# A change to a kernel

A Trainium2 kernel in raw Bass. Each change is traced through the code before it is run; then its result is given, and at the end why.

## The inputs

From the reference program:

~~~python
D_MODEL = 1024
BATCH = 1
SEQ = 512
DEPTH = 2
HEAD_DIM = 64
ATTN_HQ = 8
ATTN_HKV = 2
ATTN_GROUP = ATTN_HQ // ATTN_HKV
WINDOW = 128
ATTN_BLOCK = 128
ROT_DIM = HEAD_DIM // 4
ROPE_THETA = 500000.0
DN_H = 4
DN_DK = 64
DN_DV = 64
DN_CONV = 4
DN_CHUNK = 64
CV_GROUPS = 4
CV_C = CV_GROUPS * HEAD_DIM
CV_K = 31
ATTN_QW = ATTN_HQ * HEAD_DIM
ATTN_KVW = ATTN_HKV * HEAD_DIM
DN_KW = DN_H * DN_DK
DN_VW = DN_H * DN_DV
D_MIX = ATTN_QW + DN_VW + CV_C
IN_SIZES = (ATTN_QW, ATTN_KVW, ATTN_KVW, DN_KW, DN_KW, DN_VW, DN_H, DN_H, DN_VW, 2 * CV_C)
N_IN = ATTN_QW + 2 * ATTN_KVW + 2 * DN_KW + 2 * DN_VW + 2 * DN_H + 2 * CV_C
D_FF = 2816
N_EXPERTS = 8
TOP_K = 2
D_FF_EXPERT = 1024
N_DENSE = (DEPTH + 1) // 2
N_MOE = DEPTH // 2
EPS = 1e-6
kernel_name = 'hymba_style_swa_deltanet_conformer_moe_adaln'
~~~

The reference program's inputs, by name, type and shape:

~~~text
x: float32 [1, 512, 1024]
c: float32 [1, 1024]
positions: int32 [1, 512]
ada_w: float32 [2, 2, 1024, 3072]
ada_b: float32 [2, 2, 3072]
norm_mix_g: float32 [2, 1024]
norm_ffn_g: float32 [2, 1024]
w_in: float32 [2, 1024, 2312]
attn_sinks: float32 [2, 8]
dn_conv_w: float32 [2, 4, 768]
dn_a_log: float32 [2, 4]
dn_dt_bias: float32 [2, 4]
dn_norm_g: float32 [2, 64]
cv_dw_w: float32 [2, 31, 256]
cv_dw_b: float32 [2, 256]
cv_ln_g: float32 [2, 256]
cv_ln_b: float32 [2, 256]
w_out: float32 [2, 1024, 1024]
ffn_w_gate: float32 [1, 1024, 2816]
ffn_w_up: float32 [1, 1024, 2816]
ffn_w_down: float32 [1, 2816, 1024]
router_w: float32 [1, 1024, 8]
router_b: float32 [1, 8]
moe_w_gate: float32 [1, 8, 1024, 1024]
moe_w_up: float32 [1, 8, 1024, 1024]
moe_w_down: float32 [1, 8, 1024, 1024]
final_norm_g: float32 [1024]
~~~

## The kernel

This version passes the check below. Parts that the changes do not touch are left out, as marked.

~~~python
import numpy as np
import concourse.bass as bass
from concourse import mybir
from contextlib import ExitStack
F32 = mybir.dt.float32
F32R = mybir.dt.float32r
I32 = mybir.dt.int32
ALU = mybir.AluOpType
ACT = mybir.ActivationFunctionType
AX = mybir.AxisListType
P = 128
D = 1024
S = 512
DC = D // P
# ... lines 15 to 22 left out
D_FF = 2816
FC = D_FF // P
NE = 8
FE = 1024 // P
N_IN_TILES = 18
EPS = 1e-6
NEG = -1.0e30
Q0, K0, V0, DQ, DK, DV, DZ, CA, CB = 0, 4, 5, 6, 8, 10, 12, 14, 16
C_COLS = {}
_at = 0
# ... lines 33 to 39 stand in the diff
P_COLS = {}
_at = 0
for _n, _w in (("adab", 96), ("ng", 4 * DC), ("fg", DC), ("c", DC), ("wba", DEPTH * DC * 8), ("dtb", DEPTH),
# ... lines 43 to 47 left out
N_PAR = _at
T_IN = [0, 70 + 16]
T_OUT = [18, 70 + 16 + 18]
# ... lines 51 to 64 stand in the diff
        lo, hi = C_COLS[name]
        c[:a.shape[0], lo:hi] = a.reshape(a.shape[0], hi - lo)
    p = np.arange(P)
# ... lines 68 to 90 left out
    put("reset", np.tile((np.arange(S) % 64 != 0) * 1.0, (P, 1)))
# ... lines 92 to 100 left out
    put("invf", np.where(d < ROT, inv[d % (ROT // 2)], 0.0)[:, None])
    put("rotm", (d < ROT)[:, None] * 1.0)
    put("nrotm", (d >= ROT)[:, None] * 1.0)
# ... lines 104 to 111 stand in the diff
            return stack.enter_context(nc.sbuf_tensor(name, [P] + shape, dt))
        sems = {}
        def sem(name):
            if name not in sems:
                sems[name] = ctx.enter_context(nc.semaphore(name))
            return sems[name]
# ... lines 118 to 120 left out
        hhi = sb("hhi", [DC, S], F32R)
        hlo = sb("hlo", [DC, S], F32R)
# ... lines 123 to 125 left out
        mod = sb("mod", [96])
        sclg = sb("sclg", [4, DC])
        small = sb("small", [256])
        cosb = sb("cosb", [S])
        sinb = sb("sinb", [S])
        rstd = sb("rstd", [S])
        with ExitStack() as room:
            scr = sb("scr", [17 * 1024], stack=room)
            proj = sb("proj", [N_IN_TILES, S], stack=room)
# ... lines 135 to 140 left out
        with ExitStack() as room:
            ghi = sb("ghi", [FC, S], F32R, stack=room)
            glo = sb("glo", [FC, S], F32R, stack=room)
# ... lines 144 to 154 stand in the diff
            lo, hi = C_COLS[name]
            return cst[0:rows, lo:hi]
        def PR(name, n=0, w=1, rows=P):
# ... lines 158 to 188 left out
        ROTT = unit(6, 3)[:, 0:5 * S].rearrange("p (c s) -> p c s", c=5)
# ... lines 190 to 195 left out
        def _(sp):
            sp.dma_start(cst[:], consts).then_inc(sem("inputs_in"), 16)
            sp.dma_start(par[:], params).then_inc(sem("inputs_in"), 16)
            sp.dma_start(x[:], xT.rearrange("(c p) s -> p c s", p=P)).then_inc(sem("inputs_in"), 16)
            sp.dma_start(posi[:], pos.partition_broadcast(P)).then_inc(sem("inputs_in"), 16)
            def load_ada(i, j, first=False):
                if not first:
                    sp.wait_ge(sem("ada_acc"), 4 * i + j - 3)
# ... lines 204 to 207 left out
            for j in range(2):
                sp.dma_start(raw[:, j, 0:DC * P], w8[j, :, :]).then_inc(sem(f"tile_in{j}"), 16)
# ... lines 210 to 212 left out
            def load_tile(src, n, slot, g, width):
                sp.wait_ge(sem("lo_ready"), g - 1)
                sp.dma_start(raw[:, slot, 0:width], src[bass.ds(n, 1), :, :].rearrange("a p n -> p (a n)"))\
                    .then_inc(sem(f"tile_in{slot}"), 16)
            with sp.Fori(1, T_DN0 // 2) as i:
                for j in range(2):
                    load_tile(w8, 2 * i + j, j, 2 * i + j, DC * P)
# ... lines 220 to 228 stand in the diff
        @block.gpsimd
# ... lines 230 to 235 stand in the diff
            with pe.Fori(0, 12) as i:
                for j in range(4):
                    pe.wait_ge(sem("ada_acc"), 4 * i + j + 1)
# ... lines 239 to 247 left out
            def tile(g, slot, b, rhs_hi, rhs_lo, k0, kn, start, stop):
                pe.wait_ge(sem("lo_ready"), g + 1)
                n = 0
                for k in range(kn):
                    w_hi = whi[:, slot, k * P:(k + 1) * P]
                    w_lo = wlo[:, slot, k * P:(k + 1) * P]
                    for a, r in ((w_hi, rhs_hi), (w_hi, rhs_lo), (w_lo, rhs_hi)):
                        ins = pe.matmul(ps[:, b, :], a, r[:, k0 + k, :], start=(start and n == 0),
                                        stop=(stop and n == 3 * kn - 1))
                        n += 1
                ins.then_inc(sem("tile_done"), 1)
            def pairs(iters, g0, u0, rhs_hi, rhs_lo, base=0, ubase=0, hidden=None):
                with pe.Fori(0, iters) as i:
                    for j in range(2):
                        if hidden is not None and j == 0:
                            pe.wait_ge(sem("glo_ready"), hidden)
                        pe.wait_ge(sem(f"bank_free{j}"), u0 + ubase + i)
                        tile(g0 + base + 2 * i + j, j, j, rhs_hi, rhs_lo, 0, DC, True, True)
            def h_ready(s):
                pe.wait_ge(sem("h_ready"), 8 * s + 8)
            for layer in range(DEPTH):
# ... lines 269 to 391 left out
                for n in range(2):
                    ins = pe.matmul(ps[:, 3, :], C("ones"), proj[:, CB + n, :], start=(n == 0), stop=(n == 1))
                ins.then_inc(sem("cvar_done"), 1)
# ... lines 395 to 402 stand in the diff
                        for j in range(2):
                            pe.wait_ge(sem(f"bank_free{j}"), U_DN0 + i)
                            for half in range(2):
# ... lines 406 to 427 stand in the diff
            count = {}
            def mark(ins, name, n=1):
                count[name] = count.get(name, 0) + n
                ins.then_inc(sem(name), 1)
                act.wait_ge(sem(name), count[name])
            def split(slot, g, use, width=DC * P):
                act.wait_ge(sem(f"tile_in{slot}"), use)
                if not (isinstance(g, int) and g < 2):
                    act.wait_ge(sem("tile_done"), g - 1)
                act.activation(whi[:, slot, 0:width], raw[:, slot, 0:width], ACT.Copy).then_inc(sem("hi_ready"), 1)
# ... lines 438 to 444 stand in the diff
                act.wait_ge(sem("ssum_ready"), s + 1)
                act.activation(rstd[:], ps[:, 2, :], ACT.Sqrt, scale=1.0 / D, bias=C("eps")).then_inc(sem("rms_ready"), 1)
                if s == 4:
                    return
                for k in range(DC):
# ... lines 450 to 456 stand in the diff
            act.activation(sinb[:], ang[:, 2, :], ACT.Sin).then_inc(sem("sincos"), 1)
            act.activation(cosb[:], ang[:, 3, :], ACT.Sin).then_inc(sem("sincos"), 1)
# ... lines 459 to 461 left out
            for layer in range(DEPTH):
                v = layer + 1
                norm(2 * layer)
                g0 = T_IN[layer]
                with act.Fori(0, 9) as i:
                    for j in range(2):
                        split(j, g0 + 2 * i + j + 2, 16 * i + 8 * g0 + 32)
                        act.wait_ge(sem("tile_done"), g0 + 2 * i + j + 1)
                        act.activation(proj[:, bass.ds(2 * i + j, 1), :], ps[:, j:j + 1, :], ACT.Copy)\
                            .then_inc(sem(f"bank_free{j}"), 1)
                for j in range(2):
                    act.wait_ge(sem(f"bank_free{j}"), U_IN[layer] + 9)
                for n in range(4):
# ... lines 475 to 485 left out
                    for a in range(2):
# ... lines 487 to 489 left out
                        act.activation(PT[:, :, lo // P:2, :],
                                       ps[:, 4:6, :].rearrange("p b (c k q) -> p (b c) k q", c=2, k=2)[:, :, lo // P:2, :],
                                       ACT.Copy).then_inc(sem("pt_ready"), 1)
# ... lines 493 to 500 left out
                act.activation(unit(11, 2)[:, 0:1024], ps[:, 2:4, :].rearrange("p b n -> p (b n)"), ACT.Sqrt,
                               scale=64.0, bias=C("eps64"))
                act.activation(unit(11, 2)[:, 1024:2048], ps[:, 4:6, :].rearrange("p b n -> p (b n)"), ACT.Sqrt,
                               bias=C("eps")).then_inc(sem("dn_norm_ready"), 1)
# ... lines 505 to 520 left out
                act.activation(UC, ps[:, 0:2, :].rearrange("p b n -> p (b n)"), ACT.Copy).then_inc(sem("uc_ready"), 1)
# ... lines 522 to 524 left out
                act.activation(unit(10), ps[:, 0:2, :].rearrange("p b n -> p (b n)"), ACT.Sqrt, scale=1.0 / 64,
                               bias=C("eps")).then_inc(sem("orms_ready"), 1)
                act.wait_ge(sem("cxc_ready"), v)
                act.activation(proj[:, CB:CB + 2, :], proj[:, 6:8, :], ACT.Square).then_inc(sem("csq_ready"), 1)
                act.wait_ge(sem("cvar_done"), v)
                act.activation(rstd[:], ps[:, 3, :], ACT.Sqrt, scale=1.0 / 256, bias=C("eps")).then_inc(sem("crms_ready"), 1)
                act.wait_ge(sem("cn_ready"), v)
                for n in range(2):
                    mark(act.activation(proj[:, 6 + n, :], proj[:, 6 + n, :], ACT.Silu,
                                        scale=PR("lng", layer * 2 + n), bias=PR("lnb", layer * 2 + n)), "cy_ready")
                act.wait_ge(sem("yd_ready"), v)
                act.activation(hhi[:], proj[:, 0:8, :], ACT.Copy).then_inc(sem("yhi_ready"), 1)
                g0 = T_OUT[layer]
# ... lines 538 to 541 left out
                def gate_up(g0, k0, u0, off=0, uoff=0):
                    def step(i, j, width):
                        split(j, g0 + off + 2 * i + j + 2, 16 * i + 8 * (g0 + off) + 32, width)
                    def one(i, width):
                        step(i, 0, width)
                        act.wait_ge(sem("tile_done"), g0 + off + 2 * i + 1)
# ... lines 548 to 557 stand in the diff
                    one = gate_up(T_GU0, 0, U_GU0)
                    with act.Fori(0, FC - 1) as i:
                        one(i, DC * P)
                    with act.Fori(FC - 1, FC) as i:
                        one(i, KD * P)
                    with act.Fori(0, 7) as i:
                        for j in range(2):
                            split(j, T_DN0 + 2 * i + j + 2, 16 * i + 8 * T_DN0 + 32, KD * P)
# ... lines 566 to 580 stand in the diff
            count = {}
            here = [0]
            def link(ins):
                here[0] += 1
                ins.then_inc(sem("dve_step"), 1)
                dve.wait_ge(sem("dve_step"), here[0])
            def mark(ins, name):
                count[name] = count.get(name, 0) + 1
                ins.then_inc(sem(name), 1)
                dve.wait_ge(sem(name), count[name])
            def tt(out, a, b, op=ALU.mult):
                return dve.tensor_tensor(out, a, b, op)
            def stt(out, a, s, b, op0=ALU.mult, op1=ALU.add):
                return dve.scalar_tensor_tensor(out=out, in0=a, scalar=s, in1=b, op0=op0, op1=op1)
            def split(slot, g, width=DC * P):
                dve.wait_ge(sem("hi_ready"), g + 1)
                dve.tensor_tensor(wlo[:, slot, 0:width], raw[:, slot, 0:width], whi[:, slot, 0:width].bitcast(F32),
                                  ALU.subtract).then_inc(sem("lo_ready"), 1)
            def norm(s):
                dve.wait_ge(sem("rms_ready"), s + 1)
                link(dve.reciprocal(rstd[:], rstd[:]))
                if s == 4:
                    for k in range(DC):
                        stt(h[:, k, :], x[:, k, :], PR("fg", k), rstd[:], ALU.mult, ALU.mult).then_inc(sem("out_ready"), 1)
# ... lines 605 to 610 stand in the diff
            dve.wait_ge(sem("inputs_in"), 64)
            two_pi = 2 * np.pi
            c1 = 6.28125
            c2 = float(np.float32(np.round((two_pi - c1) * 2 ** 17) / 2 ** 17))
# ... lines 615 to 660 left out
            for layer in range(DEPTH):
                v = layer + 1
                norm(2 * layer)
                g0 = T_IN[layer]
                with dve.Fori(0, 9) as i:
                    for j in range(2):
                        split(j, g0 + 2 * i + j + 2)
# ... lines 668 to 676 stand in the diff
                for n in range(4):
                    lo = P if n == 0 else 0
                    w = 256 - lo
# ... lines 680 to 698 left out
                for n in range(6):
                    o = unit(0, 3)[:, n * S:(n + 1) * S]
                    src = proj[:, DQ + n, :]
                    w = lambda k: PR("dconv", (layer * 6 + n) * 4 + k)
                    link(dve.tensor_scalar(o, src, w(3), None, ALU.mult))
                    for k in (2, 1, 0):
                        d = 3 - k
                        if (n, k) == (5, 0):
                            stt(o[:, d:], src[:, :S - d], w(k), o[:, d:]).then_inc(sem("dconv_done"), 1)
# ... lines 708 to 714 left out
                def taps(m):
                    for _ in range(min(m, len(tap_list))):
                        d, n = tap_list.pop(0)
                        o = proj[:, 6 + n, :]
                        src = proj[:, CA + n, :]
# ... lines 720 to 821 left out
                def residual(n, j, done, gate, uses):
                    dve.wait_ge(sem("tile_done"), done)
                    dve.wait_ge(sem(f"bank_free{j}"), uses)
                    stt(x[:, bass.ds(n, 1), :], ps[:, j:j + 1, :], mod[:, bass.ds(n + gate, 1)], x[:, bass.ds(n, 1), :])\
                        .then_inc(sem(f"bank_free{j}"), 1)
                g0 = T_OUT[layer]
                with dve.Fori(0, 4) as i:
                    for j in range(2):
                        split(j, g0 + 2 * i + j + 2)
                        residual(2 * i + j, j, g0 + 2 * i + j + 1, layer * 48 + 16, U_OUT[layer] + i)
# ... lines 832 to 849 stand in the diff
                if layer == 0:
                    with dve.Fori(0, FC - 1) as i:
# ... lines 852 to 863 left out
                    for j in range(2):
                        dve.wait_ge(sem(f"bank_free{j}"), X_USES[2])
                else:
                    def slot(n):
                        return logit[:, n * 32:(n + 1) * 32].rearrange("p (t e) -> p t e", t=4)
                    def four(n):
                        return small[:, 204 + 4 * n:208 + 4 * n]
                    def wide(ap):
                        return ap.unsqueeze(2).broadcast_to([P, 4, NE])
# ... lines 873 to 875 left out
                    for n, (src, hot) in enumerate(((0, 3), (4, 5))):
# ... lines 877 to 879 left out
                        link(dve.tensor_reduce(four(3), slot(1), AX.X, ALU.max))
                        link(tt(slot(hot), slot(1), wide(four(3)), ALU.is_equal))
# ... lines 882 to 911 stand in the diff
def _tiles(w):
    k, n = w.shape
    return w.reshape(k // P, P, n // P, P).transpose(2, 1, 0, 3).reshape(n // P, P, k)
def kernel(**inputs):
# ... lines 916 to 922 left out
    tiles = []
    for layer in range(DEPTH):
        tiles.append(_tiles(a["w_in"][layer][:, in_cols]))
        tiles.append(_tiles(a["w_out"][layer][out_rows]))
# ... lines 927 to 938 stand in the diff
    params = np.zeros((P, N_PAR), np.float32)
    def put(name, v):
        lo, hi = P_COLS[name]
        params[:v.shape[0], lo:hi] = v.reshape(v.shape[0], hi - lo)
# ... lines 943 to 952 left out
    put("dng", np.tile(a["dn_norm_g"].T, (2, 1)))
    put("cconv", a["cv_dw_w"].reshape(DEPTH, CV_K, 2, P).transpose(3, 0, 2, 1))
    for name, key in (("cb", "cv_dw_b"), ("lng", "cv_ln_g"), ("lnb", "cv_ln_b")):
        put(name, a[key].reshape(DEPTH, 2, P).transpose(2, 0, 1))
    put("rw", a["router_w"][0].reshape(DC, P, NE).transpose(1, 0, 2))
# ... lines 958 to 964 stand in the diff
    args = [nc.dram_tensor(f"in_{k}", v.shape, mybir.dt.from_np(v.dtype), kind="ExternalInput").ap()
            for k, v in arrays.items()]
# ... lines 967 to 970 left out
~~~

## The check

Each version is built for the chip and then run in the instruction-level simulator with its race detector on. The run must end, and the outputs must be finite and agree with the reference within bounds. A version can fail by a data race, a semaphore race, a deadlock, NaN or inf, wrong values, a read of memory that it has not written, or a refusal by the build. The simulator fills memory that was never written with NaN and refuses most reads of bytes that still belong to an earlier tile.

## Change 1, to the kernel above

~~~diff
--- before.py
+++ after.py
@@ -33,7 +33,7 @@
 for _n, _w in (("ident", 128), ("ones", 128), ("bones", 128), ("rot", 128), ("istk", 64), ("amask", 256),
                ("mincT", 64), ("bd", 128), ("lev", 6 * 128), ("lev1c", 64), ("reset", 512),
                ("selb", 256), ("selg", 256), ("invf", 1), ("rotm", 1), ("nrotm", 1),
-               ("eps", 1), ("eps64", 1), ("rank", 8)):
+               ("eps", 1), ("eps64", 1), ("rank", 8), ("before", 128), ("iota", 128), ("part", 1), ("blocks", 16 * 8)):
     C_COLS[_n] = (_at, _at + _w)
     _at += _w
 N_CONST = _at
@@ -51,14 +51,18 @@
 T_GU0 = 26
 T_DN0 = 70
 T_MOE = 70 + 16 + 26
-T_END = T_MOE + NE * 24
+NB = 2 * S // P + NE - 1
+NT = 24
+NUN = NT // 2
+UNITS = [("g", 0, 0), ("g", 0, 4), ("u", 0, 0), ("u", 0, 4), ("g", 1, 0), ("g", 1, 4), ("u", 1, 0), ("u", 1, 4),
+         ("d", 0, 0), ("d", 1, 0), ("d", 0, 4), ("d", 1, 4)]
 KD = FC // 2
 U_IN = [1, 1 + 9 + 4 + 22 + 4]
 U_OUT = [1 + 9, U_IN[1] + 9]
 U_GU0 = U_OUT[0] + 4
 U_DN0 = U_GU0 + 22
 U_MOE = U_OUT[1] + 4
-X_USES = [1, U_GU0, U_IN[1], U_MOE, U_MOE + NE * 12]
+X_USES = [1, U_GU0, U_IN[1], U_MOE]
 def constants():
     c = np.zeros((P, N_CONST), np.float32)
     def put(name, a):
@@ -104,8 +108,12 @@
     put("eps", np.full((P, 1), EPS))
     put("eps64", np.full((P, 1), 64 * EPS))
     put("rank", np.tile(8.0 - np.arange(8), (P, 1)))
+    put("before", (p[:, None] < p[None, :]) * 1.0)
+    put("iota", np.tile(p * 1.0, (P, 1)))
+    put("part", p[:, None] * 1.0)
+    put("blocks", np.tile(np.repeat(np.arange(16.0), 8), (P, 1)))
     return c
-def trunk(nc, xT, consts, params, pos, ada, w8, w11, outT):
+def trunk(nc, xT, consts, params, pos, ada, w8, w11, wm, outT):
     ctx = ExitStack()
     with ctx:
         def sb(name, shape, dt=F32, stack=ctx):
@@ -144,11 +152,28 @@
             sg = sb("sg", [S], stack=room)
             gt = sb("gt", [S], stack=room)
         with ExitStack() as room:
-            sb("experts_hidden", [FE, S], stack=room)
-            comb = sb("comb", [NE, S], stack=room)
-            combt = sb("combt", [S], stack=room)
-            combm = sb("combm", [S], stack=room)
-            logit = sb("logit", [4 * NE * 8], stack=room)
+            rawm = sb("rawm", [3, 4 * S], stack=room)
+            whm = sb("whm", [4, 2 * S], F32R, stack=room)
+            wlm = sb("wlm", [4, 2 * S], F32R, stack=room)
+            xgh = sb("xgh", [DC, P], F32R, stack=room)
+            xgl = sb("xgl", [DC, P], F32R, stack=room)
+            hih = sb("hih", [FE, P], F32R, stack=room)
+            hil = sb("hil", [FE, P], F32R, stack=room)
+            yh = sb("yh", [D], F32R, stack=room)
+            yl = sb("yl", [D], F32R, stack=room)
+            sgm = sb("sgm", [2, S], stack=room)
+            tm = sb("tm", [2, S], stack=room)
+            bc = sb("bc", [4, S], stack=room)
+            G = sb("G", [4, P], F32R, stack=room)
+            SC = sb("SC", [S], F32R, stack=room)
+            junk = sb("junk", [S], stack=room)
+            logit = sb("logit", [8 * 32], stack=room)
+            rt = sb("rt", [96], stack=room)
+            ebi = sb("ebi", [16], I32, stack=room)
+        def rawm_tile(t):
+            return rawm[:, t // 2 % 3, (t % 2) * 1024:(t % 2) * 1024 + 1024]
+        def lo_counts(t):
+            return (t + 1) - (t + 1) // 3, (t + 1) // 3
         h = scr[:, 0:DC * S].rearrange("p (c s) -> p c s", c=DC)
         ps = ctx.enter_context(nc.psum_tensor("ps", [P, 8, 512], F32))
         def C(name, rows=P):
@@ -220,9 +245,31 @@
             with sp.Fori(0, 8) as i:
                 for j in range(2):
                     load_tile(w11, 2 * i + j, j, 2 * i + j + T_DN0, KD * P)
-            with sp.Fori(0, (T_END + 2 - T_DN0 - 16) // 2) as i:
+            with sp.Fori(0, (T_MOE + 2 - T_DN0 - 16) // 2) as i:
                 for j in range(2):
                     load_tile(w8, 2 * i + j + T_DN0, j, 2 * i + j + T_DN0 + 16, DC * P)
+            sp.wait_ge(sem("htok_lo"), 4)
+            def load_unit(b, expert, u, first=False):
+                at = expert * NUN + u
+                if not isinstance(at, int):
+                    at = sp.snap(at, min_val=0, max_val=NE * NUN - 1)
+                if not first:
+                    back, t = (0, 2 * (u - 3) + 1) if u >= 3 else (1, 2 * (u + NUN - 3) + 1)
+                    nd, npool = lo_counts(t)
+                    sp.wait_ge(sem("lom_dve"), 16 * b + nd - 16 * back)
+                    sp.wait_ge(sem("lom_pool"), 8 * b + npool - 8 * back)
+                sp.dma_start(rawm[:, u % 3, :], wm[bass.ds(at, 1), :, :].rearrange("a p n -> p (a n)"))\
+                    .then_inc(sem(f"unit_in{u % 3}"), 16)
+            sp.wait_ge(sem("eb_ready"), 1)
+            first = sp.value_load(ebi[0:1, 0:1], min_val=0, max_val=NE - 1)
+            for u in range(NUN):
+                load_unit(0, first, u, u < 3)
+            with sp.Fori(1, NB) as b:
+                expert = sp.value_load(ebi[0:1, bass.ds(b, 1)], min_val=0, max_val=NE - 1)
+                for u in range(NUN):
+                    load_unit(b, expert, u)
+            for u in range(2):
+                load_unit(NB, 0, u)
             sp.wait_ge(sem("out_ready"), DC)
             sp.dma_start(outT.rearrange("(c p) s -> p c s", p=P), h).then_inc(sem("stored"), 16)
             sp.wait_ge(sem("stored"), 16)
@@ -230,6 +277,16 @@
         def _(pool):
             for name in ("bank_free0", "bank_free1", "glo_ready"):
                 pool.sem_inc(sem(name), 1)
+            pool.sem_inc(sem("tilem_done"), 4)
+            pool.sem_inc(sem("xm_done"), DC)
+            def low(b, t):
+                pool.wait_ge(sem("him_ready"), NT * b + t + 1)
+                pool.tensor_tensor(wlm[:, t % 4, :], rawm_tile(t), whm[:, t % 4, :].bitcast(F32), ALU.subtract)\
+                    .then_inc(sem("lom_pool"), 1)
+            with pool.Fori(0, NB) as b:
+                for t in range(2, NT, 3):
+                    low(b, t)
+            low(NB, 2)
         @block.tensor
         def _(pe):
             pe.wait_ge(sem("inputs_in"), 64)
@@ -395,8 +452,8 @@
                 pe.wait_ge(sem("ylo_ready"), v)
                 pairs(4, T_OUT[layer], U_OUT[layer], hhi, hlo)
                 squares(2 * layer + 1)
-                h_ready(2 * layer + 1)
                 if layer == 0:
+                    h_ready(1)
                     pairs(FC, T_GU0, U_GU0, hhi, hlo)
                     pe.wait_ge(sem("glo_ready"), 1 + FC)
                     with pe.Fori(0, 4) as i:
@@ -406,22 +463,95 @@
                                 tile(T_DN0 + 4 * i + 2 * j + half, half, j, ghi, glo, half * KD, KD,
                                      half == 0, half == 1)
                 else:
+                    pe.wait_ge(sem("hs_ready"), 4 * DC)
                     for t in range(4):
                         for k in range(DC):
                             ins = pe.matmul(ps[:, 3, t * NE:(t + 1) * NE], h[:, k, t * P:(t + 1) * P],
                                             PR("rw", k * NE, NE), start=(k == 0), stop=(k == DC - 1))
                     ins.then_inc(sem("logits_done"), 1)
-                    pe.wait_ge(sem("combine_ready"), 1)
-                    for t in range(4):
-                        ins = pe.transpose(ps[0:NE, 4, t * P:(t + 1) * P], logit[:, 64 + t * NE:64 + (t + 1) * NE], C("ident"))
-                    ins.then_inc(sem("combt_done"), 1)
-                    for e in range(NE):
-                        pe.wait_ge(sem("combm_ready"), e + 1)
-                        pe.matmul(ps[:, 5, :], C("ones", NE), combm[0:NE, :], start=True, stop=True)\
-                            .then_inc(sem("comb_done"), 1)
-                    with pe.Fori(0, NE) as e:
-                        pairs(FE, T_MOE, U_MOE, hhi, hlo, 24 * e, 12 * e)
-                        pairs(4, T_MOE + 16, U_MOE + 8, ghi, glo, 24 * e, 12 * e, 1 + FC + FE + FE * e)
+                    for c in range(4):
+                        if c >= 2:
+                            pe.wait_ge(sem("htok_lo"), c - 1)
+                        for k in range(DC):
+                            ins = pe.transpose(ps[:, 6 * (c % 2) + k // 4, (k % 4) * P:(k % 4) * P + P],
+                                               h[:, k, c * P:(c + 1) * P], C("ident"))
+                        ins.then_inc(sem("htok_done"), 1)
+                    pe.wait_ge(sem("sel_ready"), 1)
+                    sel = logit[:, 224:256]
+                    for c in range(4):
+                        for c2 in range(c + 1):
+                            pe.matmul(ps[:, 4, c * NE:(c + 1) * NE], C("before") if c2 == c else C("ones"),
+                                      sel[:, c2 * NE:(c2 + 1) * NE], start=(c2 == 0), stop=(c2 == c))
+                    for c in range(4):
+                        ins = pe.matmul(ps[:, 5, 0:NE], C("ones"), sel[:, c * NE:(c + 1) * NE], start=(c == 0), stop=(c == 3))
+                    ins.then_inc(sem("ranks_done"), 1)
+                    for q in range(4):
+                        pe.wait_ge(sem("diag_ready"), q + 1)
+                        if q:
+                            pe.wait_ge(sem("bc_ready"), q)
+                        pe.matmul(ps[:, 2, :], C("ones"), junk[:], start=True, stop=True).then_inc(sem("bc_done"), 1)
+                    def gather(b):
+                        pe.wait_ge(sem("G_ready"), 1 + b)
+                        for half, part in ((0, hhi), (2, hlo)):
+                            tok = part[:].rearrange("p c s -> p (c s)").rearrange("p (c d) -> p c d", c=4)
+                            for k in range(DC):
+                                for c in range(4):
+                                    ins = pe.matmul(ps[:, half + k // 4, (k % 4) * P:(k % 4) * P + P],
+                                                    tok[:, c, k * P:(k + 1) * P], G[:, c, :], start=(c == 0), stop=(c == 3))
+                            ins.then_inc(sem("gather_done"), 1)
+                    def scatter(chunks, b):
+                        for n in chunks:
+                            if n >= 4:
+                                pe.wait_ge(sem("xm_done"), DC * b + DC + n - 3)
+                            pe.matmul(ps[:, 4 + n % 4, :], yh[:, n * P:(n + 1) * P], SC[:], start=True, stop=False)
+                            pe.matmul(ps[:, 4 + n % 4, :], yl[:, n * P:(n + 1) * P], SC[:], start=False, stop=True)\
+                                .then_inc(sem("scatter_done"), 1)
+                    def turn(b, half):
+                        pe.wait_ge(sem("tm_ready"), 2 * b + half + 1)
+                        for q in range(4):
+                            ins = pe.transpose(ps[:, 4 + half, q * P:(q + 1) * P], tm[:, half, q * P:(q + 1) * P], C("ident"))
+                        ins.then_inc(sem("turn_done"), 1)
+                    pe.wait_ge(sem("htok_lo"), 4)
+                    gather(0)
+                    with pe.Fori(0, NB) as b:
+                        for t in range(NT):
+                            what, half, k0 = UNITS[t // 2]
+                            k0 += 2 * (t % 2)
+                            if t == 0:
+                                pe.wait_ge(sem("xgl_ready"), b + 1)
+                            if t == 4:
+                                pe.wait_ge(sem("y_ready"), b + 1)
+                                pe.wait_ge(sem("SC_ready"), b + 1)
+                                scatter(range(0, 4), b)
+                            if t == 8:
+                                scatter(range(4, 8), b)
+                            if t == 12:
+                                pe.wait_ge(sem("xm_done"), DC * b + 2 * DC)
+                                turn(b, 0)
+                            if t == 16:
+                                pe.wait_ge(sem("hil_ready"), 2 * b + 1)
+                            if t == 20:
+                                turn(b, 1)
+                                gather(b + 1)
+                                pe.wait_ge(sem("hil_ready"), 2 * b + 2)
+                            nd, npool = lo_counts(t)
+                            if t % 3 == 2:
+                                pe.wait_ge(sem("lom_pool"), 8 * b + npool)
+                            else:
+                                pe.wait_ge(sem("lom_dve"), 16 * b + nd)
+                            bank = {"g": 2 * half, "u": 2 * half + 1, "d": 6 + half}[what]
+                            ah, al = (hih, hil) if what == "d" else (xgh, xgl)
+                            for q in range(2):
+                                k = k0 + q
+                                w_hi = whm[:, t % 4, q * S:(q + 1) * S]
+                                w_lo = wlm[:, t % 4, q * S:(q + 1) * S]
+                                pe.matmul(ps[:, bank, :], ah[:, k, :], w_hi, start=(k == 0), stop=False)
+                                pe.matmul(ps[:, bank, :], ah[:, k, :], w_lo, start=False, stop=False)
+                                ins = pe.matmul(ps[:, bank, :], al[:, k, :], w_hi, start=False, stop=(k == DC - 1))
+                            ins.then_inc(sem("tilem_done"), 1)
+                    pe.wait_ge(sem("y_ready"), NB + 1)
+                    pe.wait_ge(sem("SC_ready"), NB + 1)
+                    scatter(range(DC), NB)
             squares(4)
         @block.scalar
         def _(act):
@@ -438,7 +568,9 @@
             def use_of(g_half):
                 return 16 * g_half + 16
             def norm(s):
-                if s:
+                if s == 4:
+                    act.wait_ge(sem("xm_done"), DC * (NB + 2))
+                elif s:
                     for j in range(2):
                         act.wait_ge(sem(f"bank_free{j}"), X_USES[s])
                 act.activation(h, x[:], ACT.Square).then_inc(sem("sq_ready"), 1)
@@ -450,7 +582,8 @@
                     act.wait_ge(sem("hn_ready"), 8 * s + k + 1)
                     mark(act.activation(h[:, k, :], h[:, k, :], ACT.Identity, scale=sclg[:, s, k:k + 1],
                                         bias=mod[:, s * 24 + k:s * 24 + k + 1]), "hs_ready")
-                    act.activation(hhi[:, k, :], h[:, k, :], ACT.Copy).then_inc(sem("hhi_ready"), 1)
+                    if s < 3:
+                        act.activation(hhi[:, k, :], h[:, k, :], ACT.Copy).then_inc(sem("hhi_ready"), 1)
             act.wait_ge(sem("inputs_in"), 64)
             act.activation(cact[:, 0:DC], PR("c", 0, DC), ACT.Silu).then_inc(sem("cact_ready"), 1)
             act.wait_ge(sem("ang_ready"), 2)
@@ -548,10 +681,7 @@
                         act.wait_ge(sem("bank_free1"), u0 + uoff + i)
                         act.activation(sg[:], ps[:, 0, :], ACT.Silu).then_inc(sem("bank_free0"), 1)
                         step(i, 1, width)
-                        if layer == 0:
-                            act.wait_ge(sem("bank_free1"), u0 + uoff + i + 1)
-                        else:
-                            act.wait_ge(sem("gt_ready"), k0 - FC + i + 1)
+                        act.wait_ge(sem("bank_free1"), u0 + uoff + i + 1)
                         act.activation(ghi[:, bass.ds(i, 1), :], gt[:].unsqueeze(1), ACT.Copy).then_inc(sem("ghi_ready"), 1)
                     return one
                 if layer == 0:
@@ -566,15 +696,50 @@
                     for j in range(2):
                         split(j, T_DN0 + 16 + j, 16 * 7 + 8 * T_DN0 + 32)
                 else:
+                    for c in range(4):
+                        act.wait_ge(sem("htok_done"), c + 1)
+                        act.activation(hhi[:, 2 * c:2 * c + 2, :], ps[:, 6 * (c % 2):6 * (c % 2) + 2, :], ACT.Copy)\
+                            .then_inc(sem("htok_hi"), 1)
                     act.wait_ge(sem("route_in"), 1)
                     act.activation(small[:, 212:216], small[:, 212:216], ACT.Exp).then_inc(sem("route_exp"), 1)
-                    with act.Fori(0, NE) as e:
-                        one = gate_up(T_MOE, FC + FE * e, U_MOE, 24 * e, 12 * e)
-                        with act.Fori(0, FE) as i:
-                            one(i, DC * P)
-                        with act.Fori(0, 4) as i:
-                            for j in range(2):
-                                split(j, T_MOE + 16 + 24 * e + 2 * i + j + 2, 16 * i + 8 * (T_MOE + 16 + 24 * e) + 32)
+                    for q in range(4):
+                        act.wait_ge(sem("bc_done"), q + 1)
+                        act.activation(bc[:, q, :], ps[:, 2, :], ACT.Copy).then_inc(sem("bc_ready"), 1)
+                    def high(b, t):
+                        if t % 2 == 0:
+                            act.wait_ge(sem(f"unit_in{t // 2 % 3}"), 64 * b + 16 * (t // 6) + 16)
+                        act.wait_ge(sem("tilem_done"), NT * b + t + 1)
+                        act.activation(whm[:, t % 4, :], rawm_tile(t), ACT.Copy).then_inc(sem("him_ready"), 1)
+                    def tokens(b):
+                        act.wait_ge(sem("gather_done"), 2 * b + 1)
+                        act.activation(xgh[:], ps[:, 0:2, :].rearrange("p b (k s) -> p (b k) s", s=P), ACT.Copy)\
+                            .then_inc(sem("xgh_ready"), 1)
+                    def hidden(b, half):
+                        act.wait_ge(sem("turn_done"), 2 * b + half + 1)
+                        act.activation(hih[:, 4 * half:4 * half + 4, :],
+                                       ps[:, 4 + half, :].rearrange("p (k s) -> p k s", s=P), ACT.Copy)\
+                            .then_inc(sem("hih_ready"), 1)
+                    for t in range(4):
+                        high(0, t)
+                    tokens(0)
+                    with act.Fori(0, NB) as b:
+                        for t in range(NT):
+                            if t + 4 < NT:
+                                high(b, t + 4)
+                            else:
+                                high(b + 1, t + 4 - NT)
+                            if t in (3, 11):
+                                act.activation(sgm[:, t // 8, :], ps[:, 2 * (t // 8), :], ACT.Silu)\
+                                    .then_inc(sem("sgm_ready"), 1)
+                            if t == 11:
+                                hidden(b, 0)
+                            if t == 19:
+                                hidden(b, 1)
+                                tokens(b + 1)
+                            if t == 23:
+                                act.wait_ge(sem("pslot_ready"), b + 1)
+                                act.activation(yh[:], ps[:, 6:8, :].rearrange("p b n -> p (b n)"), ACT.Copy,
+                                               scale=rt[:, 80:81]).then_inc(sem("yh_ready"), 1)
             norm(4)
         @block.vector
         def _(dve):
@@ -605,6 +770,8 @@
                     return
                 for k in range(DC):
                     tt(h[:, k, :], x[:, k, :], rstd[:]).then_inc(sem("hn_ready"), 1)
+                if s == 3:
+                    return
                 for k in range(DC):
                     dve.wait_ge(sem("hhi_ready"), 8 * s + k + 1)
                     tt(hlo[:, k, :], h[:, k, :], hhi[:, k, :].bitcast(F32), ALU.subtract).then_inc(sem("h_ready"), 1)
@@ -668,9 +835,9 @@
                 dve.wait_ge(sem("ba_done"), v)
                 dve.tensor_copy(BA, ps[0:8, 3, :]).then_inc(sem("ba_copied"), 1)
                 dve.wait_ge(sem("rot_done"), v)
-                bc = lambda ap: ap.unsqueeze(1).broadcast_to([P, 5, S])
-                link(tt(ROTT, ps[:, 2:7, :], bc(sinb[:])))
-                link(tt(proj[:, 0:5, :], proj[:, 0:5, :], bc(cosb[:])))
+                five = lambda ap: ap.unsqueeze(1).broadcast_to([P, 5, S])
+                link(tt(ROTT, ps[:, 2:7, :], five(sinb[:])))
+                link(tt(proj[:, 0:5, :], proj[:, 0:5, :], five(cosb[:])))
                 tt(proj[:, 0:5, :], proj[:, 0:5, :], ROTT, ALU.add).then_inc(sem("rope_done"), 1)
                 dve.wait_ge(sem("vt_done"), v)
                 dve.tensor_copy(VTOK, ps[:, 7, :].rearrange("p (n d) -> p n d", n=4)).then_inc(sem("vtok_ready"), 1)
@@ -832,18 +999,13 @@
                 for j in range(2):
                     dve.wait_ge(sem(f"bank_free{j}"), X_USES[2 * layer + 1])
                 norm(2 * layer + 1)
-                def gate_up(i, g0, k0, u0, width, e=None):
+                def gate_up(i, g0, k0, u0, width):
                     for j in range(2):
                         split(j, g0 + 2 * i + j + 2, width)
                     dve.wait_ge(sem("tile_done"), g0 + 2 * i + 2)
                     dve.wait_ge(sem("bank_free0"), u0 + i + 1)
                     dve.wait_ge(sem("glo_ready"), k0 + i + 1)
-                    if e is None:
-                        tt(gt[:].unsqueeze(1), ps[:, 1:2, :], sg[:].unsqueeze(1)).then_inc(sem("bank_free1"), 1)
-                    else:
-                        tt(gt[:].unsqueeze(1), ps[:, 1:2, :], sg[:].unsqueeze(1)).then_inc(sem("bank_free1"), 1)
-                        dve.wait_ge(sem("bank_free1"), u0 + i + 1)
-                        tt(gt[:].unsqueeze(1), gt[:].unsqueeze(1), comb[:, bass.ds(e, 1), :]).then_inc(sem("gt_ready"), 1)
+                    tt(gt[:].unsqueeze(1), ps[:, 1:2, :], sg[:].unsqueeze(1)).then_inc(sem("bank_free1"), 1)
                     dve.wait_ge(sem("ghi_ready"), k0 + i + 1)
                     tt(glo[:, bass.ds(i, 1), :], gt[:].unsqueeze(1), ghi[:, bass.ds(i, 1), :].bitcast(F32), ALU.subtract)\
                         .then_inc(sem("glo_ready"), 1)
@@ -882,30 +1044,129 @@
                         if n == 0:
                             link(stt(slot(4), slot(3), NEG, slot(0)))
                     mark(tt(four(2), four(1), four(0), ALU.subtract), "route_in")
+                    mark(tt(slot(7), slot(3), slot(5), ALU.add), "sel_ready")
+                    for c in range(4):
+                        dve.wait_ge(sem("htok_hi"), c + 1)
+                        tt(hlo[:, 2 * c:2 * c + 2, :], ps[:, 6 * (c % 2):6 * (c % 2) + 2, :],
+                           hhi[:, 2 * c:2 * c + 2, :].bitcast(F32), ALU.subtract).then_inc(sem("htok_lo"), 1)
+                    dve.wait_ge(sem("ranks_done"), 1)
+                    cnt, nblk, incl, base = (rt[:, 8 * q:8 * q + 8] for q in range(4))
+                    link(dve.tensor_copy(cnt, ps[:, 5, 0:NE]))
+                    link(dve.tensor_scalar(nblk, cnt, 0.0, None, ALU.is_gt))
+                    for q in range(1, 4):
+                        link(stt(nblk, cnt, float(q * P), nblk, ALU.is_gt, ALU.add))
+                    link(dve.tensor_tensor_scan(incl, C("ones")[:, 0:NE], nblk, 0.0, ALU.mult, ALU.add))
+                    link(tt(base, incl, nblk, ALU.subtract))
+                    link(dve.tensor_scalar(base, base, float(P), None, ALU.mult))
+                    link(tt(slot(6), ps[:, 4, 0:32].rearrange("p (t e) -> p t e", t=4),
+                            base.unsqueeze(1).broadcast_to([P, 4, NE]), ALU.add))
+                    for hot, q in ((3, 4), (5, 5)):
+                        link(tt(slot(1), slot(hot), slot(6)))
+                        link(dve.tensor_reduce(four(q), slot(1), AX.X, ALU.add))
+                    eb3 = junk[:, 0:128].rearrange("p (b e) -> p b e", b=16)
+                    link(tt(eb3, incl.unsqueeze(1).broadcast_to([P, 16, NE]),
+                            C("blocks").rearrange("p (b e) -> p b e", b=16), ALU.is_le))
+                    link(dve.tensor_reduce(rt[:, 40:56], eb3, AX.X, ALU.add))
+                    link(dve.tensor_scalar(rt[:, 40:56], rt[:, 40:56], float(NE - 1), None, ALU.min))
+                    mark(dve.tensor_copy(ebi[:], rt[:, 40:56]), "eb_ready")
                     dve.wait_ge(sem("route_exp"), 1)
                     link(dve.tensor_scalar(four(3), four(2), 1.0, None, ALU.add))
                     link(dve.reciprocal(four(3), four(3)))
                     link(tt(four(2), four(2), four(3)))
-                    link(tt(slot(3), slot(3), wide(four(3))))
-                    link(tt(slot(5), slot(5), wide(four(2))))
-                    mark(tt(slot(2), slot(3), slot(5), ALU.add), "combine_ready")
-                    dve.wait_ge(sem("combt_done"), 1)
-                    link(dve.tensor_copy(combt[0:NE, :], ps[0:NE, 4, :]))
-                    for e in range(NE):
-                        mark(dve.tensor_scalar(combm[0:NE, :], combt[0:NE, :], C("ident", NE)[:, e:e + 1], None, ALU.mult),
-                             "combm_ready")
-                        dve.wait_ge(sem("comb_done"), e + 1)
-                        link(dve.tensor_copy(comb[:, e, :], ps[:, 5, :]))
-                    with dve.Fori(0, NE) as e:
-                        with dve.Fori(0, FE) as i:
-                            gate_up(i, T_MOE + 24 * e, FC + FE * e, U_MOE + 12 * e, DC * P, e)
-                        with dve.Fori(0, 4) as i:
-                            for j in range(2):
-                                split(j, T_MOE + 16 + 24 * e + 2 * i + j + 2)
-                                residual(2 * i + j, j, T_MOE + 16 + 24 * e + 2 * i + j + 1, 72 + 16,
-                                         U_MOE + 8 + 12 * e + i)
-                    for j in range(2):
-                        dve.wait_ge(sem(f"bank_free{j}"), X_USES[4])
+                    diag = junk[:].rearrange("p (c j) -> p c j", c=4)
+                    ident3 = C("ident").unsqueeze(1).broadcast_to([P, 4, P])
+                    def along(ap4):
+                        return ap4.unsqueeze(2).broadcast_to([P, 4, P])
+                    for q, src in enumerate((4, 5, 3, 2)):
+                        if q:
+                            dve.wait_ge(sem("bc_done"), q)
+                        mark(tt(diag, ident3, along(four(src))), "diag_ready")
+                    dve.wait_ge(sem("bc_done"), 4)
+                    dve.wait_ge(sem("bc_ready"), 4)
+                    jcol, pslot = rt[:, 56:57], rt[:, 80:81]
+                    link(dve.tensor_copy(jcol, C("part")))
+                    dve.memset(yh[:].bitcast(I32), 0).then_inc(sem("zeroed"), 1)
+                    dve.memset(SC[:].bitcast(I32), 0).then_inc(sem("SC_ready"), 1)
+                    dve.memset(yl[:].bitcast(I32), 0).then_inc(sem("y_ready"), 1)
+                    iota3 = C("iota").unsqueeze(1).broadcast_to([P, 4, P])
+                    j4 = junk[:].rearrange("p (c j) -> p c j", c=4)
+                    PER = 9
+                    local = [0]
+                    def step(ins, b):
+                        local[0] += 1
+                        ins.then_inc(sem("block_step"), 1)
+                        dve.wait_ge(sem("block_step"), PER * b + local[0])
+                    def token_to_slot(link):
+                        link(tt(G[:], along(four(4)), iota3, ALU.is_equal))
+                        link(tt(j4, along(four(5)), iota3, ALU.is_equal))
+                        tt(G[:], G[:].bitcast(F32), j4, ALU.add).then_inc(sem("G_ready"), 1)
+                        link(dve.tensor_scalar(small[:, 220:228], small[:, 220:228], -float(P), None, ALU.add))
+                    def slot_to_token(link):
+                        link(stt(junk[:], bc[:, 0, :], jcol, bc[:, 2, :], ALU.is_equal, ALU.mult))
+                        link(dve.tensor_reduce(rt[:, 81:82], junk[:], AX.X, ALU.add))
+                        link(stt(junk[:], bc[:, 1, :], jcol, bc[:, 3, :], ALU.is_equal, ALU.mult))
+                        link(dve.tensor_reduce(rt[:, 82:83], junk[:], AX.X, ALU.add))
+                        tt(pslot, rt[:, 81:82], rt[:, 82:83], ALU.add).then_inc(sem("pslot_ready"), 1)
+                        link(dve.tensor_scalar(junk[:], bc[:, 0, :], jcol, None, ALU.is_equal))
+                        link(stt(SC[:], bc[:, 1, :], jcol, junk[:], ALU.is_equal, ALU.add))
+                        dve.tensor_scalar(jcol, jcol, float(P), None, ALU.add).then_inc(sem("SC_ready"), 1)
+                    def low(b, t):
+                        if t % 3 != 2:
+                            dve.wait_ge(sem("him_ready"), NT * b + t + 1)
+                            tt(wlm[:, t % 4, :], rawm_tile(t), whm[:, t % 4, :].bitcast(F32), ALU.subtract)\
+                                .then_inc(sem("lom_dve"), 1)
+                    def tokens(b):
+                        dve.wait_ge(sem("gather_done"), 2 * b + 2)
+                        dve.tensor_copy(xgl[:], ps[:, 2:4, :].rearrange("p b (k s) -> p (b k) s", s=P))\
+                            .then_inc(sem("xgl_ready"), 1)
+                    def add(n, b):
+                        dve.wait_ge(sem("scatter_done"), DC * b + n + 1)
+                        dve.wait_ge(sem("xm_done"), DC * b + n + 1)
+                        stt(x[:, n, :], ps[:, 4 + n % 4, :], mod[:, 88 + n:89 + n], x[:, n, :]).then_inc(sem("xm_done"), 1)
+                    def times(b, half):
+                        dve.wait_ge(sem("tilem_done"), NT * b + 8 * half + 12)
+                        dve.wait_ge(sem("sgm_ready"), 2 * b + half + 1)
+                        tt(tm[:, half, :], sgm[:, half, :], ps[:, 2 * half + 1, :]).then_inc(sem("tm_ready"), 1)
+                    def hidden(b, half):
+                        dve.wait_ge(sem("hih_ready"), 2 * b + half + 1)
+                        tt(hil[:, 4 * half:4 * half + 4, :], ps[:, 4 + half, :].rearrange("p (k s) -> p k s", s=P),
+                           hih[:, 4 * half:4 * half + 4, :].bitcast(F32), ALU.subtract).then_inc(sem("hil_ready"), 1)
+                    token_to_slot(link)
+                    for t in range(4):
+                        low(0, t)
+                    tokens(0)
+                    with dve.Fori(0, NB) as b:
+                        for t in range(NT):
+                            if t + 4 < NT:
+                                low(b, t + 4)
+                            else:
+                                low(b + 1, t + 4 - NT)
+                            if t == 3:
+                                for n in range(4):
+                                    add(n, b)
+                            if t == 7:
+                                times(b, 0)
+                                for n in range(4, DC):
+                                    add(n, b)
+                            if t == 9:
+                                slot_to_token(lambda ins: step(ins, b))
+                            if t == 11:
+                                hidden(b, 0)
+                            if t == 13:
+                                token_to_slot(lambda ins: step(ins, b))
+                            if t == 15:
+                                times(b, 1)
+                            if t == 19:
+                                hidden(b, 1)
+                                tokens(b + 1)
+                            if t == 23:
+                                dve.wait_ge(sem("yh_ready"), b + 1)
+                                stt(yl[:], ps[:, 6:8, :].rearrange("p b n -> p (b n)"), pslot, yh[:].bitcast(F32),
+                                    ALU.mult, ALU.subtract).then_inc(sem("y_ready"), 1)
+                    assert local[0] == PER, local
+                    for n in range(DC):
+                        add(n, NB)
+                    dve.wait_ge(sem("xm_done"), DC * (NB + 2))
             norm(4)
 def _chunks(a):
     return a.reshape((-1, P) + a.shape[1:]).swapaxes(0, 1)
@@ -927,12 +1188,11 @@
         if layer == 0:
             g, u = _tiles(a["ffn_w_gate"][0]), _tiles(a["ffn_w_up"][0])
             tiles.append(np.stack([g, u], 1).reshape(-1, P, D))
-    for e in range(NE):
-        g, u = _tiles(a["moe_w_gate"][0, e]), _tiles(a["moe_w_up"][0, e])
-        tiles.append(np.stack([g, u], 1).reshape(-1, P, D))
-        tiles.append(_tiles(a["moe_w_down"][0, e]))
     tiles.append(np.zeros((2, P, D), np.float32))
     w8 = np.concatenate(tiles)
+    which = {"g": a["moe_w_gate"][0], "u": a["moe_w_up"][0], "d": a["moe_w_down"][0]}
+    wm = np.stack([which[m][:, k * P:(k + 4) * P, f * S:(f + 1) * S].reshape(NE, 4, P, S).transpose(0, 2, 1, 3)
+                   for m, f, k in UNITS], 1).reshape(NE * NUN, P, 4 * S)
     wd = _tiles(a["ffn_w_down"][0]).reshape(DC, P, 2, KD * P)
     w11 = wd.transpose(0, 2, 1, 3).reshape(2 * DC, P, KD * P)
     ada = a["ada_w"].reshape(4, DC, P, 12, 256).transpose(0, 3, 2, 1, 4).reshape(48, P, DC * 256)
@@ -958,7 +1218,7 @@
     put("rb", np.broadcast_to(a["router_b"], (P, NE)))
     arrays = {
         "xT": a["x"][0].T, "consts": constants(), "params": params, "pos": a["positions"],
-        "ada": ada, "w8": w8, "w11": w11,
+        "ada": ada, "w8": w8, "w11": w11, "wm": wm,
     }
     nc = _bacc.Bacc("TRN2", target_bir_lowering=False, num_devices=1)
     arrays = {k: np.ascontiguousarray(v) for k, v in arrays.items()}
~~~

### Trace

1. Hunks in order.
   - Constants: `before`, `iota`, `part`, `blocks` columns. NB = 2*512/128+7 = 15, NT = 24, NUN = 12, a `UNITS` list; `X_USES` loses its last entry.
   - Fourth SBUF room: `experts_hidden`, `comb` and others go; `rawm`, `whm`, `wlm`, `xgh`, `xgl`, `hih`, `hil`, `yh`, `yl`, `sgm`, `tm`, `bc`, `G`, `SC`, `junk`, `rt`, `ebi` come in.
   - Sync: shorter w8 loop, then unit loads into three `rawm` slots (`unit_in0..2`, `lom_dve`, `lom_pool`).
   - Pool: seeds `tilem_done` by 4 and `xm_done` by 8; does every third low part.
   - Tensor: router, token transposes, ranks, broadcasts, then gather/scatter/turn and the block loop over banks 0-7.
   - Scalar: `high`, `tokens`, `hidden`, `yh`; norm changes. Vector: routing, `low`, `tokens`, `add`, `times`, `hidden`, `yl`.
   - Host: `wm` array; w8 without expert tiles.

2. Tile counts. w8 holds tiles up to T_MOE without the 16 of w11, plus 2 zero tiles. The sync loop makes (112+2-86)/2 = 14 trips of 2. The split-ahead of layer 1's output loop stops at T_MOE+1. These agree.

3. `rawm` slots. Unit u waits on tile 2(u-3)+1. For u=3, b=0, t=1: `lo_counts(1)` = (2, 0), so `lom_dve` ≥ 2. For u=0, b=1, t=19: (14, 6), so `lom_dve` ≥ 16+14-16 = 14 and `lom_pool` ≥ 6. Both name the tiles that last used slot 0. The trailing loads u=0,1 with b=15 feed `high(NB, 0..3)`. The ring closes.

4. Room overlay. In bytes per partition, `rawm` covers 0-24K of the room, and `scr` starts the first room, so `h` (16K) lies under `rawm` slots 0 and 1. Do the first loads overwrite `h` too early? `sp.wait_ge(sem("htok_lo"), 4)` puts them after all four transposes of `h`. `logit` lies at about 102K, clear of `h`. The start is ordered; the end is taken up in step 9.

5. Router banks. Token chunks alternate banks 0-1 and 6-7, with `htok_lo` c-1 before reuse. Bank 2's broadcasts wait `bc_ready` q. `gather(0)` writes banks 0-3 after `G_ready` 1, which the Vector engine gives only after `bc_ready` 4. `junk` is rewritten only after `bc_done`. Closed.

6. Block 0 handover of the gathered tokens. PE runs `gather(0)`, giving `gather_done` 1 after banks 0-1 and 2 after banks 2-3. ACT, after `high(0, 0..3)`, runs `tokens(0)`: it waits `gather_done` 1, reads `ps[:, 0:2, :]`, writes `xgh`, and increments `xgh_ready`. DVE, after `low` of tiles 0, 1 and 3, waits `gather_done` 2, copies banks 2-3 to `xgl`, and increments `xgl_ready`.
   - PE at b=0, t=0 waits `xgl_ready` ≥ 1 and `lom_dve` ≥ 1. Its first matmul reads `xgh[:, 0, :]` and writes bank 0 with start=True.
   - Does either wait imply ACT's copy is finished? `lom_dve` 1 needs `him_ready` 1, from `high(0, 0)`. `xgl_ready` 1 follows `low(0, 3)`, which needs `him_ready` 4, from `high(0, 3)`. All four `high` calls precede `tokens(0)` on ACT. DVE's `tokens` waits on PE alone.
   - `xgh_ready` appears in an increment and in no wait. Pool's `low(0, 2)` needs only `him_ready` 3.
   - So nothing orders ACT's read of banks 0-1 and write of `xgh` before PE's write of bank 0 and read of `xgh`. The Trainium skill's PSUM page says TensorE and ScalarE on one bank and quadrant at once raise a collision; engines order only through semaphores.

7. Is it the same in later blocks? In trip b, ACT runs `tokens(b+1)` at t=19 and `high(b+1, 0)` at t=20. PE's tile 0 of block b+1 needs `lom_dve` 16(b+1)+1, hence `him_ready` 24(b+1)+1, which comes after the copy in ACT's FIFO. Later blocks are covered; only block 0, whose prologue puts `tokens(0)` last, is not.

8. Other loop edges.
   - `scatter` at t=4 of block b waits `y_ready` b+1 and `SC_ready` b+1. The memsets supply the first count; the `yh` memset precedes them in DVE's queue. Banks 6-7 were read before `y_ready`.
   - `SC` is rewritten at t=9, after `add` 4-7 waited `scatter_done` 8b+8.
   - `step` calls: 6 in `slot_to_token` and 3 in `token_to_slot`, which is PER = 9.
   - `yh` at t=23: `high(b+1, 3)` waits `tilem_done` 24b+28 = 4+24(b+1), so all down tiles are finished. `pslot` is next written after `yh_ready`.
   - `gather(b+1)` at t=20 follows `turn(b, 1)`, whose `tm_ready` 2b+2 covers the `sgm` and `times` reads of banks 0-3.
   - `xm_done` at n=4, b=0 needs 9, the seed 8 plus the first add. No deadlock appears: PE's tile 0 needs only four `high` tiles, which the seed of 4 allows.

9. The end of the room. The pool's last call is `low(NB, 2)`, reading `rawm_tile(2)`, slot 1, room bytes 8K-12K. Final `norm(4)` waits `xm_done` 8*17 = 136 on ACT, then writes `h`, room bytes 0-16K.
   - Does 136 imply that the pool read is done? 136 = 8 + 8*16 follows DVE's adds, which follow PE scatters. PE's largest `lom_pool` wait is 8*14+8 = 120, at t=23 of b=14. The call `low(NB, 2)` makes it 121, for which nobody waits; sync's u=1 load with b=15 asks less.
   - ACT's write over `rawm` slot 1 is therefore unordered with the pool's read, a second gap of the same kind.

10. Operand legality. `yl` takes one PSUM tensor, SBUF `yh` and an SBUF scalar; `hil` takes one PSUM input. The pool operands `wlm`, `rawm`, `whm` are all SBUF. Each PSUM output is at most 512 fp32. No printed refusal arises.

11. Weighing. Block 0's unordered `xgh` and bank 0-1 access comes first and follows from the wait graph on every schedule, even if ACT's copy often finishes earlier in time. The closing `low(NB, 2)` against `h` is second. Values and counts otherwise hold. The forecast is that the race detector reports a data race.

Verdict before the run: it fails with a data race (chance of passing: 6 in 100).

### Result

The version failed with a data race.

~~~text
RaceCondition: Single-core race (core 0)
READ(xgh) without proper synchronization with prior op WRITE(xgh) which is Activation instruction #413, but this READ is only synchronized with Activation instructions through #412.
Prior Instruction I-3460 : ACT Activation wait:S[gather_done]>=1 out=[dt.float32r@xgh_set:[[1024, 128], [1, 1024]]] in=[dt.float32@ps_set:[[4096, 128], [1, 1024]], 0, 1, 0] func=ActivationFunctionType.Copy  update:S[xgh_ready]++1
Current Instruction I-2456 :  PE Matmult wait:S[lom_dve]>=R[PE_tmp_2453] out=[dt.float32@ps_set:[[4096, 128], [1, 512]]] in=[dt.float32r@whm_set:[[4096, 128], [1, 512]], dt.float32r@xgh_set:[[1024, 128], [1, 128]]] start_tensor_calc=True stop_tensor_calc=False tile_size=(128, 128) tile_position=(0, 0) 
~~~

## Trying a fix

Step 6 found this: the READ of `xgh` by I-2456, released by `lom_dve`, is ordered through Activation #412 but not #413, the `tokens(0)` copy that increments `xgh_ready`. PE must wait for that count. Step 9's closing `low(NB, 2)` read needs `lom_pool` 121 before `h` is written.

~~~diff
--- before.py
+++ after.py
@@ -519,4 +519,5 @@
                             k0 += 2 * (t % 2)
                             if t == 0:
+                                pe.wait_ge(sem("xgh_ready"), b + 1)
                                 pe.wait_ge(sem("xgl_ready"), b + 1)
                             if t == 4:
@@ -571,4 +572,5 @@
                 if s == 4:
                     act.wait_ge(sem("xm_done"), DC * (NB + 2))
+                    act.wait_ge(sem("lom_pool"), 8 * NB + 1)
                 elif s:
                     for j in range(2):
~~~

`xgh_ready` reaches b+1 when `tokens(b)` has read banks 0-1 and written `xgh`, so tile 0 follows both. `tokens(0)` needs only `gather(0)` and four `high` tiles allowed by the seed of 4, so no cycle arises. Pool makes 8*15+1 = 121 increments, so ACT's closing wait can be met. No memory is added. The remaining risk is a hidden race, or wrong values in the routing, which the first message stopped short of checking. Chance of passing: 82 in 100.

The patched version passed the check.

The run confirms that both added waits build, end and give agreeing outputs; it was not repeated on a chip. The `xgh_ready` wait cures the reported fault; from block 1 on it adds no order, since `lom_dve` already covers that copy. The `lom_pool` wait gives up only the overlap of the final `norm(4)` with the pool's last `low(NB, 2)`, and no run tested it alone.

## Why change 1 failed

The deciding rule is that engines order only through semaphores, as the Trainium skill's overview of the architecture has it: an increment that no wait asks for orders nothing. Later blocks are protected by ACT's queue, where `tokens(b+1)` stands before `high(b+1, 0)`; the prologue reverses that order. The lines are new with the change, so nothing protected them before it.

On a chip. PE may read `xgh` before it is written, and its first matmul writes bank 0 while ACT may still read it, which the PSUM page calls a collision. Whether it happens depends on timing; not run on a chip.

The trace in hindsight. Step 6 decided it, and step 7 rightly limits the gap to block 0. Recounts of steps 3, 8 and 9 hold: 14 and 6 for slot 0, 6 + 3 = 9 `step` calls, 136 on `xm_done`, 120 as PE's largest `lom_pool` wait against 121 issued. Step 9's second fault stands in the printed code, but the failing run stopped earlier, so no run shows it reported. The patched version lacks it: ACT waits 121, which that last call completes. The pass leaves no sign of the deadlock or refusal that steps 8 and 10 did not find.

To carry over. When a software-pipelined loop gets a hand-written prologue, recheck the first trip separately: a consumer covered in later trips by a neighbouring semaphore may be uncovered when the prologue issues the producer after the instruction that semaphore counts.
